# A change to a kernel

A Trainium2 kernel in Tile for eight cores. Each change is traced through the code before it is run; then its result is given, and at the end why.

## The inputs

From the reference program:

~~~python
D_MODEL = 2048
BATCH = 1
SEQ = 256
DEPTH = 1
GRID_W = 64
CTX_LEN = 256
HEAD_DIM = 128
N_HEADS = D_MODEL // HEAD_DIM
N_KV_HEADS = N_HEADS // 4
WINDOW = 128
BLOCK = 128
C_CONV = D_MODEL
CONV_K = 31
FFN_HIDDEN = -(-8 * D_MODEL // (3 * 256)) * 256
ROPE_BASE = 10000.0
ALPHA = (2.0 * DEPTH) ** 0.25
BETA = (8.0 * DEPTH) ** -0.25
EPS = 1e-6
NEG_INF = -1e30
Q_COLS = N_HEADS * HEAD_DIM
KV_COLS = N_KV_HEADS * HEAD_DIM
OFF_K = Q_COLS
OFF_V = OFF_K + KV_COLS
OFF_GLU = OFF_V + KV_COLS
OFF_GATE = OFF_GLU + 2 * C_CONV
IN_COLS = OFF_GATE + 2 * D_MODEL
kernel_name = 'hybrid_gqa_conformer_dit_layer'
_first_inputs = setup_float32
_narrow_inputs = setup_float32
~~~

The reference program's inputs, by name, type and shape, before any split over the cores:

~~~text
x: bfloat16 [1, 256, 2048]
c: bfloat16 [1, 2048]
ctx: bfloat16 [1, 256, 2048]
c_ctx: bfloat16 [2048]
w_mod: bfloat16 [1, 2048, 12288]
b_mod: bfloat16 [1, 12288]
w_in: bfloat16 [1, 2048, 11264]
attn_sink: bfloat16 [1, 16]
conv_w: bfloat16 [1, 31, 2048]
conv_b: bfloat16 [1, 2048]
conv_norm_g: bfloat16 [1, 2048]
conv_norm_b: bfloat16 [1, 2048]
w_attn_proj: bfloat16 [1, 2048, 2048]
w_conv_proj: bfloat16 [1, 2048, 2048]
w_out: bfloat16 [1, 2048, 2048]
ln1_g: bfloat16 [1, 2048]
ln1_b: bfloat16 [1, 2048]
w_ffn_in: bfloat16 [1, 2048, 11264]
w_ffn_out: bfloat16 [1, 5632, 2048]
ln2_g: bfloat16 [1, 2048]
ln2_b: bfloat16 [1, 2048]
~~~

## The kernel

This version passes the check below.

~~~python
from contextlib import ExitStack
import numpy as np
import concourse.bass as bass
from concourse import mybir
BF = mybir.dt.bfloat16
F32 = mybir.dt.float32
ACT = mybir.ActivationFunctionType
ALU = mybir.AluOpType
AX = mybir.AxisListType
G8 = [list(range(8))]
M8 = ("core_a", "core_b", "hbm")
D = 2048
EPS = 1e-6
ALPHA = 2.0 ** 0.25
SCALE = 128 ** -0.5
FH = 5632
HL = 704
def input_shard_spec():
    return {
        "conv_w": (None, None, M8),
        "conv_b": (None, M8),
        "conv_norm_g": (None, M8),
        "conv_norm_b": (None, M8),
        "ln1_g": (None, M8),
        "ln1_b": (None, M8),
        "ln2_g": (None, M8),
        "ln2_b": (None, M8),
        "attn_sink": (None, M8),
        "w_attn_proj": (None, None, M8),
        "w_conv_proj": (None, None, M8),
        "w_out": (None, None, M8),
        "w_ffn_out": (None, None, M8),
    }
def _tables():
    rows = 256 // 64
    row = np.repeat(np.arange(rows), 64).astype(np.float32)
    col = np.tile(np.arange(64), rows).astype(np.float32)
    inv = (10000.0 ** (-np.arange(32, dtype=np.float32) / 32)).astype(np.float32)
    ar = row[None, :] * inv[:, None]
    ac = col[None, :] * inv[:, None]
    ang = np.concatenate([ar, ar, ac, ac], axis=0)
    eye = np.eye(128, dtype=np.float32)
    rot = np.zeros((128, 128), np.float32)
    for base in (0, 64):
        for i in range(32):
            rot[base + 32 + i, base + i] = -1.0
            rot[base + i, base + 32 + i] = 1.0
    i = np.arange(128)[:, None]
    j = np.arange(128)[None, :]
    m0 = np.where(j <= i, 0.0, -1e30)
    m1 = np.where(j >= i, 0.0, -1e30)
    kv = np.concatenate([np.concatenate([np.cos(ang), np.sin(ang)], axis=1),
                         np.concatenate([np.ones_like(ang), np.zeros_like(ang)], axis=1)], axis=0)
    return np.concatenate([np.cos(ang), np.sin(ang), eye, rot, m0, m1], axis=1).astype(np.float32), kv.astype(np.float32)
def kernel(tc, ins, outs):
    nc = tc.nc
    out = outs[0]
    pe, dve, act, pool, sp = nc.tensor, nc.vector, nc.scalar, nc.gpsimd, nc.sync
    tabs = _tables()
    table = nc.inline_tensor(tabs[0], name="const_table")
    kv_table = nc.inline_tensor(tabs[1], name="kv_table")
    with ExitStack() as es:
        cst = es.enter_context(tc.sbuf_pool(name="cst", bufs=1))
        wp = es.enter_context(tc.sbuf_pool(name="wp", bufs=49))
        big = es.enter_context(tc.sbuf_pool(name="big", bufs=7))
        wk = es.enter_context(tc.sbuf_pool(name="wk", bufs=2))
        ps = es.enter_context(tc.psum_pool(name="ps", bufs=1))
        es.enter_context(tc.manual_schedule())
        def pmm(shape=(128, 512), dt=F32):
            return ps.tile(list(shape), dt, name="mm", tag="mm", bufs=6)
        def ptp(shape=(128, 1024), dt=BF):
            return ps.tile(list(shape), dt, name="tp", tag="tp", bufs=2)
        def slot(shape):
            return big.tile(list(shape), BF, name="slot", tag="slot")
        def f1k(shape=(128, 256)):
            return wk.tile(list(shape), F32, name="f1k", tag="f1k", bufs=8)
        def m1k(shape, dt=BF):
            return wk.tile(list(shape), dt, name="m1k", tag="m1k", bufs=7)
        def b1k(shape):
            return wk.tile(list(shape), BF, name="b1k", tag="b1k", bufs=6)
        stream = []
        depth = [4]
        def sync_dep(i, on):
            tc.add_manual_dep(i.ins, on.ins.name,
                              mybir.DependencyInfo(mybir.DependencyClass.Sync, mybir.DependencyReason.DATA),
                              reason="bounded DMA queue")
        def sload(dst, src, after=None):
            i = sp.dma_start(out=dst, in_=src)
            if len(stream) >= depth[0]:
                sync_dep(i, stream[-depth[0]])
            if after is not None:
                sync_dep(i, after)
            stream.append(i)
        W_raw = []
        def piece():
            return wp.tile([128, 1024], BF, name="wpc", tag="wpc")
        def load_cols(src, off, ncol, kper=4, nk=16, after=None):
            r = []
            for j in range(0, nk, kper):
                v = piece()[:, 0:kper * ncol].rearrange("p (k c) -> p k c", c=ncol)
                sload(v, src.rearrange("(k p) c -> p k c", p=128)[:, j:j + kper, off], (after or {}).get(j // kper))
                r.append(v)
            W_raw.append(r)
            return lambda k, c0, c1: r[k // kper][:, k % kper, c0:c1]
        xx, cc_ = slot((128, 2, D)), slot((128, 2, D))
        x_t = [xx[:, 0, :], xx[:, 1, :]]
        c_t = [cc_[:, 0, :], cc_[:, 1, :]]
        sload(x_t[0], ins["x"][0, 0:128, :])
        sload(x_t[1], ins["x"][0, 128:256, :])
        eye_t = cst.tile([128, 128], BF, name="eye")
        eye = eye_t[:]
        dve.memset(eye, 0.0)
        rowc = cst.tile([32, 128], BF, name="rowc")
        pool.dma_start(out=rowc[0:16, :], in_=ins["c"][0, :].rearrange("(j p) -> j p", p=128))
        pool.dma_start(out=rowc[16:32, :], in_=ins["c_ctx"].rearrange("(j p) -> j p", p=128))
        pool.affine_select(out=eye, in_=eye, pattern=[[-1, 128]], compare_op=ALU.not_equal, fill=1.0, base=0, channel_multiplier=1)
        tab = cst.tile([128, 1024], BF, name="tab")
        nh = cst.tile([128, 2], F32, name="nh")
        dve.memset(nh[:], -0.5)
        warm = cst.tile([128, 2], F32, name="warm")
        act.activation(warm[:], nh[:], ACT.Tanh)
        pid = sp.partition_id()
        wmod, win = ins["w_mod"][0], ins["w_in"][0]
        c256 = pid * 256
        W = {}
        W["sh1"] = load_cols(wmod, bass.ds(c256, 256), 256)
        W["sc1"] = load_cols(wmod, bass.ds(c256 + 2048, 256), 256)
        rows = cst.tile([128, 128], BF, name="rows")
        dve.memset(rows[:], 0.0)
        bm = ins["b_mod"][0, :].rearrange("(s c) -> s c", s=6)
        ppid = pool.partition_id()
        for j in range(2):
            pool.dma_start(out=rows[j:10:2, :], in_=bm[0:5, bass.ds(ppid * 256 + j * 128, 128)])
        for i in range(2):
            pool.dma_start(out=rows[20 + 31 * i:51 + 31 * i, :], in_=ins["conv_w"][0, :, i * 128:(i + 1) * 128])
        tabk = cst.tile([128, 512], BF, name="tabk")
        rows2 = cst.tile([10, 128], BF, name="rows2")
        cosT, sinT = tab[:, 0:256], tab[:, 256:512]
        rot = tab[:, 640:768]
        masks = [tab[:, 768:896], tab[:, 896:1024]]
        ones_c = cst.tile([128, 1], BF, name="ones_c")
        dve.memset(ones_c[:], 1.0)
        ones8 = cst.tile([8, 1], F32, name="ones8")
        dve.memset(ones8[:], 1.0 / D)
        ones32 = cst.tile([128, 128], F32, name="ones32")
        dve.memset(ones32[:], 1.0)
        upad = cst.tile([128, 2, 288], BF, name="upad")
        dve.memset(upad[:], 0.0)
        hall_ = [slot((128, 8, 512)) for _ in range(2)]
        def hl(k, a, b):
            return hall_[k // 8][:, k % 8, a:b]
        def ln_stats(t, mid=None):
            st = wk.tile([128, 4, 6], F32, name="bst")
            for s in range(4):
                dve.bn_stats(st[:, s, :], t[:, s * 512:(s + 1) * 512])
                if s == 1 and mid is not None:
                    mid()
            mv = wk.tile([128, 2], F32, name="bmv")
            dve.bn_aggr(mv[:], st[:].rearrange("p a b -> p (a b)"))
            rs = wk.tile([128, 1], F32, name="brs")
            dve.tensor_scalar(mv[:, 1:2], mv[:, 1:2], EPS, None, ALU.add)
            pool.tensor_tensor(rs[:], mv[:, 1:2], nh[:, 0:1], ALU.pow)
            return mv, rs
        def ln_norm(t, mv, rs):
            dve.tensor_scalar(t, t, mv[:, 0:1], rs[:], ALU.subtract, ALU.mult)
        def tr_group(tiles, jg):
            p = ptp()
            pv = p[:].rearrange("p (j t) -> p j t", j=4)
            for tb in range(2):
                for jj in range(4):
                    pe.transpose(pv[:, jj, tb * 128:(tb + 1) * 128], tiles[tb][:, (jg * 4 + jj) * 128:(jg * 4 + jj + 1) * 128], eye)
            return pv
        s0 = ln_stats(x_t[0])
        ptc = ptp((128, 32))
        pe.transpose(ptc[:], rowc[:], eye[0:32, 0:32])
        cv_ = cst.tile([128, 32], F32, name="cvec")
        dve.tensor_copy(cv_[:], ptc[:])
        th = cst.tile([128, 32], F32, name="th")
        act.activation(th[:], cv_[:], ACT.Tanh, scale=0.5)
        ptr = ptp((128, 128))
        silu = cst.tile([128, 2, 16], BF, name="silu")
        vt = cst.tile([128, 128], F32, name="vt")
        hw = cst.tile([128, 62], F32, name="hw")
        def mid():
            ln_norm(x_t[0], *s0)
            dve.scalar_tensor_tensor(th[:], th[:], 1.0, cv_[:], ALU.add, ALU.mult)
            dve.tensor_scalar(silu[:].rearrange("p a b -> p (a b)"), th[:], 0.5, None, ALU.mult)
            pe.transpose(ptr[:], rows[:], eye)
            dve.tensor_copy(vt[:], ptr[:])
            dve.tensor_scalar(hw[:], vt[:, 20:82], 0.5, None, ALU.mult)
        s1 = ln_stats(x_t[1], mid)
        ln_norm(x_t[1], *s1)
        diag = [slot((128, 31, 128)) for _ in range(2)]
        dq = [(i, t_) for i in range(2) for t_ in range(31)]
        def mk_diag(eng, n):
            for _ in range(min(n, len(dq))):
                i, t_ = dq.pop(0)
                d, sc = diag[i][:, t_, :], hw[:, 31 * i + t_:31 * i + t_ + 1]
                if eng is act:
                    act.activation(d, eye, ACT.Copy, scale=sc)
                else:
                    eng.tensor_scalar(d, eye, sc, None, ALU.mult)
        mk_diag(act, 9)
        pm = pmm((128, 4, 2))
        def mod_mv(c0, w, k0, k1):
            for k in range(k0, k1):
                for i in range(2):
                    pe.matmul(pm[:, c0 + i, :], lhsT=w(k, i * 128, i * 128 + 128), rhs=silu[:, :, k],
                              start=(k == 0 and c0 == 0 and i == 0), stop=(k == 15 and c0 == 2 and i == 1))
        mod_mv(0, W["sh1"], 0, 16)
        mod_mv(2, W["sc1"], 0, 16)
        xpv = [tr_group(x_t, 0), tr_group(x_t, 1)]
        modm = cst.tile([128, 4, 2], F32, name="modm")
        for v_ in range(2):
            dve.tensor_tensor(modm[:, 0:2, v_], pm[:, 0:2, v_], vt[:, 0:2], ALU.add)
            mready = dve.scalar_tensor_tensor(modm[:, 2:4, v_], pm[:, 2:4, v_], 1.0, vt[:, 2:4], ALU.add, ALU.add)
        moda = cst.tile([128, 8, 8], F32, name="moda")
        def bcast(cc, sem, every, mine, pat="R p f -> S p R f"):
            inc = cc.remote_dma_broadcast_einops(every, mine, remote_sem=sem, repeat=pat)
            cc.wait_inc(sem, inc, acquire=[every])
        with tc.collective(replica_groups=G8, shared_outs=[moda[:]], sems=1) as cc:
            bcast(cc, cc.sems[0], moda[:], modm[:].rearrange("p a b -> p (a b)"))
        mk_diag(act, 9)
        mk_diag(dve, 10)
        pool.dma_start(out=tab[:], in_=table[:])
        pool.dma_start(out=tabk[:], in_=kv_table[bass.ds((ppid % 2) * 128, 128), :])
        for n, nm in enumerate(("conv_b", "conv_norm_g", "conv_norm_b", "ln1_g", "ln1_b")):
            pool.dma_start(out=rows2[2 * n:2 * n + 2, :], in_=ins[nm][0, :].rearrange("(j p) -> j p", p=128))
        xo = cst.tile([128, 2, 256], BF, name="xo")
        for tb in range(2):
            pool.dma_start(out=xo[:, tb, :], in_=x_t[tb][:, bass.ds(ppid * 256, 256)])
        sink = cst.tile([128, 2], BF, name="sink")
        pool.dma_start(out=sink[:], in_=ins["attn_sink"][0:1, :].to_broadcast([128, 2]))
        fvec = cst.tile([128, 5, 256], BF, name="fvec")
        for n, nm in enumerate(("ln2_g", "ln2_b", "ln1_g", "ln1_b")):
            pool.dma_start(out=fvec[:, n, :], in_=ins[nm][0:1, :].to_broadcast([128, 256]))
        pool.dma_start(out=fvec[:, 4, :], in_=bm[5:6, bass.ds(ppid * 256, 256)].to_broadcast([128, 256]))
        glu_w = {"gt": [], "a": []}
        for j in range(4):
            for nm, off in (("gt", 5120), ("a", 3072)):
                v = piece()[:].rearrange("p (k c) -> p k c", c=256)
                sload(v, win.rearrange("(k p) c -> p k c", p=128)[:, 4 * j:4 * j + 4, bass.ds(c256 + off, 256)],
                      mready if (j == 1 and nm == "gt") else None)
                glu_w[nm].append(v)
        W["gt"] = lambda k, c0, c1: glu_w["gt"][k // 4][:, k % 4, c0:c1]
        W["a"] = lambda k, c0, c1: glu_w["a"][k // 4][:, k % 4, c0:c1]
        W["q"] = load_cols(win, bass.ds(c256, 256), 256)
        sload(c_t[0], ins["ctx"][0, 0:128, :])
        sload(c_t[1], ins["ctx"][0, 128:256, :])
        W["kv"] = load_cols(win, bass.ds((pid // 2) * 128 + (pid % 2) * 512 + 2048, 128), 128, kper=8)
        W["ga"] = load_cols(win, bass.ds(c256 + 7168, 256), 256)
        W["gc"] = load_cols(win, bass.ds(c256 + 9216, 256), 256)
        W["wc"] = load_cols(ins["w_conv_proj"][0], slice(0, 256), 256)
        W["wa"] = load_cols(ins["w_attn_proj"][0], slice(0, 256), 256)
        W["g1"] = load_cols(wmod, bass.ds(c256 + 4096, 256), 256)
        W["sc2"] = load_cols(wmod, bass.ds(c256 + 8192, 256), 256)
        W["sh2"] = load_cols(wmod, bass.ds(c256 + 6144, 256), 256)
        wfi = ins["w_ffn_in"][0]
        W["g2"] = load_cols(wmod, bass.ds(c256 + 10240, 256), 256)
        W["wo"] = load_cols(ins["w_out"][0], slice(0, 256), 256)
        W["fg0"] = load_cols(wfi, bass.ds(pid * HL, 256), 256)
        W["fu0"] = load_cols(wfi, bass.ds(pid * HL + FH, 256), 256)
        W["fg1"] = load_cols(wfi, bass.ds(pid * HL + 256, 448), 448, kper=2)
        W["fu1"] = load_cols(wfi, bass.ds(pid * HL + (FH + 256), 448), 448, kper=2)
        fg1_p, fu1_p = W_raw[-2:]
        wfo = ins["w_ffn_out"][0].rearrange("(r h) c -> r h c", r=8)
        WO = {}
        for ch in range(2):
            for rp in range(4):
                v = piece()[:].rearrange("p (r t c) -> p r t c", r=2, t=2)
                for rr in range(2):
                    sload(v[:, rr], wfo[2 * rp + rr, ch * 256:(ch + 1) * 256, :].rearrange("(t p) c -> p t c", p=128))
                    for tt in range(2):
                        WO[(2 * rp + rr, 2 * ch + tt)] = v[:, rr, tt, :]
        for rq in range(2):
            v = piece()[:].rearrange("p (r c) -> p r c", r=4)
            sload(v, wfo[4 * rq:4 * rq + 4, 512:640, :].rearrange("r p c -> p r c"))
            for rr in range(4):
                WO[(4 * rq + rr, 4)] = v[:, rr, :]
        v = piece()[:].rearrange("p (r c) -> p r c", r=4)
        for par in range(2):
            sload(v[64 * par:64 * par + 64], wfo[par:8:2, 640:704, :].rearrange("r p c -> p r c"))
        for q in range(4):
            WO[(q, 5)] = v[:, q, :]
        def mod_one(eng, dst, src, k, v_):
            R, i = k // 2, k % 2
            sc = moda[:, R, (2 + i) * 2 + v_:(2 + i) * 2 + v_ + 1]
            sh = moda[:, R, i * 2 + v_:i * 2 + v_ + 1]
            if eng is act:
                act.activation(dst, src, ACT.Identity, bias=sh, scale=sc)
            else:
                dve.tensor_scalar(dst, src, sc, sh, ALU.mult, ALU.add)
        def mod_group(pv, jg, v_):
            for jj in range(4):
                k = jg * 4 + jj
                mod_one(act if jg % 2 else dve, hl(k, v_ * 256, v_ * 256 + 256), pv[:, jj, :], k, v_)
        def proj(dst, w, c0, rhs, nk=16):
            for k in range(nk):
                pe.matmul(dst, lhsT=w(k, c0, c0 + 128), rhs=rhs(k), start=(k == 0), stop=(k == nk - 1))
        hx = lambda k: hl(k, 0, 256)
        pgs = [pmm() for _ in range(4)]
        def glu(k0, k1):
            for k in range(k0, k1):
                for n in range(4):
                    pe.matmul(pgs[n][:, 0:256], lhsT=W["gt" if n < 2 else "a"](k, (n % 2) * 128, (n % 2) * 128 + 128), rhs=hx(k),
                              start=(k == 0), stop=(k == 15))
        mod_group(xpv[0], 0, 0)
        mod_group(xpv[1], 1, 0)
        glu(0, 4)
        xpv.append(tr_group(x_t, 2))
        mod_group(xpv[2], 2, 0)
        glu(4, 8)
        xpv.append(tr_group(x_t, 3))
        mod_group(xpv[3], 3, 0)
        glu(8, 16)
        mk_diag(dve, 62)
        eye32 = cst.tile([128, 128], F32, name="eye32")
        dve.tensor_copy(eye32[:], eye)
        for i in range(2):
            tg = f1k()
            act.activation(tg[:], pgs[i][:, 0:256], ACT.Tanh, scale=0.5)
            dve.scalar_tensor_tensor(upad[:, i, 15:271], tg[:], 1.0, pgs[2 + i][:, 0:256], ALU.add, ALU.mult)
        ptr2 = ptp((128, 10))
        pe.transpose(ptr2[:], rows2[:], eye[0:10, 0:10])
        dve.tensor_copy(vt[:, 10:20], ptr2[:])
        half = cst.tile([128, 4], F32, name="half")
        dve.tensor_scalar(half[:], vt[:, 12:16], 0.5, None, ALU.mult)
        pxo = ptp((128, 2, 256))
        for i in range(2):
            for tb in range(2):
                pe.transpose(pxo[:, i, tb * 128:(tb + 1) * 128], xo[:, tb, i * 128:(i + 1) * 128], eye)
        xa = cst.tile([128, 2, 256], F32, name="xa")
        act.activation(xa[:], pxo[:], ACT.Copy, scale=ALPHA)
        qT = m1k([128, 2, 256])
        vs = m1k([128, 4, 128])
        y = m1k([128, 2, 256])
        ysq = m1k([128, 2, 256])
        def rope_in(src, cos=cosT, sin=sinT):
            t1, t2 = b1k((128, 256)), b1k((128, 256))
            dve.tensor_tensor(t1[:], src, cos, ALU.mult)
            dve.tensor_tensor(t2[:], src, sin, ALU.mult)
            return t1, t2
        def rope_out(dst, t1, t2):
            pr = pmm()
            pe.matmul(pr[:, 0:256], lhsT=eye, rhs=t1[:], start=True, stop=False)
            pe.matmul(pr[:, 0:256], lhsT=rot, rhs=t2[:], start=False, stop=True)
            act.copy(dst, pr[:, 0:256])
        def conv(i):
            pc = pmm()
            for t_ in range(31):
                pe.matmul(pc[:, 0:256], lhsT=diag[i][:, t_, :], rhs=upad[:, i, t_:t_ + 256], start=(t_ == 0), stop=(t_ == 30))
            act.activation(y[:, i, :], pc[:, 0:256], ACT.Identity, bias=vt[:, 10 + i:11 + i])
            act.activation(ysq[:, i, :], y[:, i, :], ACT.Square)
        def ln_stats_act(t):
            junk = slot((128, D))
            sq = wk.tile([128, 2], F32, name="asq")
            act.activation(junk[:], t, ACT.Identity, accum_out=sq[:, 0:1])
            act.activation(junk[:], t, ACT.Square, accum_out=sq[:, 1:2])
            return sq
        def ln_fin_act(sq):
            mv = wk.tile([128, 3], F32, name="amv")
            rs = wk.tile([128, 1], F32, name="ars")
            dve.tensor_scalar(mv[:, 0:2], sq[:], 1.0 / D, None, ALU.mult)
            dve.tensor_tensor(mv[:, 2:3], mv[:, 0:1], mv[:, 0:1], ALU.mult)
            dve.tensor_tensor(mv[:, 1:2], mv[:, 1:2], mv[:, 2:3], ALU.subtract)
            dve.tensor_scalar(mv[:, 1:2], mv[:, 1:2], 0.0, EPS, ALU.max, ALU.add)
            pool.tensor_tensor(rs[:], mv[:, 1:2], nh[:, 0:1], ALU.pow)
            return mv, rs
        pq = pmm()
        proj(pq[:, 0:256], W["q"], 0, hx)
        rq0 = rope_in(pq[:, 0:256])
        asq = ln_stats_act(c_t[0])
        conv(0)
        sc1 = ln_stats(c_t[1])
        sc0 = ln_fin_act(asq)
        ln_norm(c_t[1], *sc1)
        ln_norm(c_t[0], *sc0)
        rope_out(qT[:, 0, :], *rq0)
        cve = cst.tile([8, 512], F32, name="cve")
        conv_all, attn_buf = slot((128, 8, 512)), slot((128, 2, 8, 256))
        attn_all = [attn_buf[:, h] for h in range(2)]
        m_buf = slot((128, 2, 8, 256))
        m_all = [m_buf[:, b] for b in range(2)]
        kv_all = slot((128, 8, 512))
        cc1_cm = tc.collective(replica_groups=G8, shared_outs=[cve[:], kv_all[:], conv_all[:], attn_all[0], attn_all[1], m_all[0], m_all[1]], sems=7)
        cc1 = cc1_cm.__enter__()
        mine_ = cst.tile([1, 512], F32, name="mine")
        def stats_send(cc, sem, ev, yb, sqb, n, off=0):
            pst = pmm((1, 512))
            for i in range(2):
                pe.matmul(pst[:, 0:n], lhsT=ones_c[:], rhs=yb(i), start=(i == 0), stop=(i == 1))
            for i in range(2):
                pe.matmul(pst[:, n:2 * n], lhsT=ones_c[:], rhs=sqb(i), start=(i == 0), stop=(i == 1))
            mine = mine_[:, off:off + 2 * n]
            dve.tensor_copy(mine, pst[:, 0:2 * n])
            bcast(cc, sem, ev, mine, "R p f -> S (R p) f")
        def stats_cols(ev, nb, nm, pst=None, off=0):
            pst = pst or pmm((128, 4))
            for kind in range(2):
                for b in range(nb):
                    c = off + kind * nb + b
                    pe.matmul(pst[:, c:c + 1], lhsT=ev[:, (kind * nb + b) * 128:(kind * nb + b + 1) * 128], rhs=ones8[:],
                              start=True, stop=True)
            sv = cst.tile([128, 4, nb], F32, name=nm)
            svf = sv[:].rearrange("p a b -> p (a b)")
            dve.tensor_copy(svf[:, 0:2 * nb], pst[:, off:off + 2 * nb])
            dve.tensor_tensor(sv[:, 2, :], sv[:, 0, :], sv[:, 0, :], ALU.mult)
            dve.tensor_tensor(sv[:, 1, :], sv[:, 1, :], sv[:, 2, :], ALU.subtract)
            dve.tensor_scalar(sv[:, 1, :], sv[:, 1, :], 0.0, EPS, ALU.max, ALU.add)
            pool.tensor_tensor(sv[:, 3, :], sv[:, 1, :], nh[:, 0:nb], ALU.pow)
            return sv
        def stats_rd(sv, nb, rd=None):
            dve.scalar_tensor_tensor(sv[:, 2, :], sv[:, 0, :], -1.0, sv[:, 3, :], ALU.mult, ALU.mult)
            rd = (wk.tile([128, 512], F32, name="rd", tag="rd", bufs=1)[:] if rd is None else rd).rearrange("p (a b t) -> p a b t", a=2, b=nb)
            for b in range(nb):
                dve.tensor_scalar(rd[:, 0, b, :], eye32[:], sv[:, 3, b:b + 1], None, ALU.mult)
                dve.tensor_scalar(rd[:, 1, b, :], eye32[:], sv[:, 2, b:b + 1], None, ALU.mult)
            return rd
        def stats_bc(rd, nb, pb=None):
            pb = pmm()[:] if pb is None else pb
            pe.matmul(pb[:, 0:256 * nb], lhsT=ones32[:], rhs=rd.rearrange("p a b t -> p (a b t)"), start=True, stop=True)
            return pb
        tga = cst.tile([128, 2, 2, 256], BF, name="tga")
        def gate(gi, g, i):
            pg = pmm()
            proj(pg[:, 0:256], W[g], i * 128, hx)
            act.activation(tga[:, gi, i, :], pg[:, 0:256], ACT.Tanh, scale=0.5)
        pq = pmm()
        proj(pq[:, 0:256], W["q"], 128, hx)
        cpv = [tr_group(c_t, 0), tr_group(c_t, 1)]
        mod_group(cpv[0], 0, 1)
        mod_group(cpv[1], 1, 1)
        cpv.append(tr_group(c_t, 2))
        cpv.append(tr_group(c_t, 3))
        mod_group(cpv[2], 2, 1)
        mod_group(cpv[3], 3, 1)
        rq1 = rope_in(pq[:, 0:256])
        pk = pmm()
        proj(pk[:], W["kv"], 0, lambda k: hl(k, 0, 512))
        kvt = m1k([128, 512])
        act.copy(kvt[:, 256:512], pk[:, 256:512])
        rk = rope_in(pk[:, 0:256], tabk[:, 0:256], tabk[:, 256:512])
        conv(1)
        rope_out(kvt[:, 0:256], *rk)
        bcast(cc1, cc1.sems[1], kv_all[:], kvt[:])
        rope_out(qT[:, 1, :], *rq1)
        gate(0, "ga", 0)
        stats_send(cc1, cc1.sems[0], cve[:], lambda i: y[:, i, :], lambda i: ysq[:, i, :], 256)
        gate(0, "ga", 1)
        sinkf = cst.tile([128, 4], F32, name="sinkf")
        dve.tensor_copy(sinkf[:, 0:2], sink[:])
        dve.tensor_scalar(sinkf[:, 2:4], sinkf[:, 0:2], -1.0, None, ALU.mult)
        sm = cst.tile([128, 4, 4], F32, name="sm")
        kv2 = wk.tile([128, 2, 512], BF, name="kv2", bufs=1)
        dpid = dve.partition_id()
        dve.tensor_copy(kv2[:], kv_all[:, bass.ds((dpid // 2) * 2, 2), :])
        kT, vT = kv2[:, 0, :], kv2[:, 1, :]
        pvt = ptp((128, 4, 128))
        def scores(h, b):
            pss = pmm()
            pe.matmul(pss[:], lhsT=qT[:, h, b * 128:(b + 1) * 128], rhs=kT, start=True, stop=False)
            o = 128 if b == 0 else 0
            pe.matmul(pss[:, o:o + 128], lhsT=eye, rhs=masks[b], start=False, stop=True)
            mx = wk.tile([128, 4], F32, name="mx", bufs=4)
            dve.reduce_max(mx[:, 0:1], pss[:], axis=AX.X)
            dve.tensor_scalar(mx[:, 1:2], mx[:, 0:1], -SCALE, sinkf[:, 2 + h:3 + h], ALU.mult, ALU.min)
            pb_ = b1k((128, 512))
            j = h * 2 + b
            act.activation(pb_[:], pss[:], ACT.Exp, bias=mx[:, 1:2], scale=SCALE, accum_out=sm[:, 0, j:j + 1])
            act.activation(sm[:, 1, j:j + 1], sinkf[:, h:h + 1], ACT.Exp, bias=mx[:, 1:2])
            return pb_
        def soft(pbs):
            dve.tensor_tensor(sm[:, 2, :], sm[:, 0, :], sm[:, 1, :], ALU.add)
            dve.reciprocal(sm[:, 3, :], sm[:, 2, :])
            for j, pb_ in enumerate(pbs):
                dve.tensor_scalar(pb_[:], pb_[:], sm[:, 3, j:j + 1], None, ALU.mult)
        def ptrans(pT, b, pb_):
            pt_ = ptp((128, 4, 128))
            for kb in range(4):
                pe.transpose(pt_[:, kb, :], pb_[:, kb * 128:(kb + 1) * 128], eye)
            act.copy(pT[:, :, b * 128:(b + 1) * 128], pt_[:])
        def av(h):
            po = pmm()
            for kb in range(4):
                pe.matmul(po[:, 0:256], lhsT=vs[:, kb, :], rhs=pTs[h][:, kb, :], start=(kb == 0), stop=(kb == 3))
            dve.tensor_copy(attn[:, h, :], po[:, 0:256])
        def gview(t, b):
            return lambda k: t[:, k // 2, (k % 2) * 256 + b * 128:(k % 2) * 256 + b * 128 + 128]
        m1s = []
        def wc_half(b):
            pc = pmm((128, 2, 128))
            for i in range(2):
                proj(pc[:, i, :], W["wc"], i * 128, gview(conv_all, b))
            m1 = f1k((128, 2, 128))
            m1s.append(m1)
            return pc
        def wc_end(b, pc):
            dve.scalar_tensor_tensor(m1s[b][:], tga[:, 1, :, b * 128:b * 128 + 128], 1.0, pc[:], ALU.add, ALU.mult)
        attn = m1k([128, 2, 256])
        pTs = [wk.tile([128, 4, 256], BF, name="pT", bufs=2) for h in range(2)]
        S = {(h, b): scores(h, b) for h in range(2) for b in range(2)}
        mv2 = cst.tile([128, 10], F32, name="mv2")
        def modvec(s):
            p = pmm((128, 2))
            for i in range(2):
                for k in range(16):
                    pe.matmul(p[:, i:i + 1], lhsT=W[s](k, i * 128, i * 128 + 128), rhs=silu[:, 0, k:k + 1], start=(k == 0), stop=(k == 15))
            return p
        pg1 = modvec("g1")
        svc = stats_cols(cve, 2, "svc")
        for kb in range(4):
            pe.transpose(pvt[:, kb, :], vT[:, kb * 128:(kb + 1) * 128], eye)
        act.copy(vs[:], pvt[:])
        dve.tensor_tensor(mv2[:, 0:2], pg1[:], vt[:, 4:6], ALU.add)
        soft([S[h, b] for h in range(2) for b in range(2)])
        rdc = stats_rd(svc, 2)
        dve.tensor_scalar(mv2[:, 0:2], mv2[:, 0:2], 0.5, None, ALU.mult)
        gate(1, "gc", 0)
        for b in range(2):
            ptrans(pTs[0], b, S[0, b])
        rmc = stats_bc(rdc, 2)
        gate(1, "gc", 1)
        cs = m1k([128, 2, 256])
        ns, t3 = [f1k() for i in range(2)], [f1k() for i in range(2)]
        for i in range(2):
            dve.tensor_tensor(ns[i][:], y[:, i, :], rmc[:, 0:256], ALU.mult)
        for i in range(2):
            dve.tensor_tensor(ns[i][:], ns[i][:], rmc[:, 256:512], ALU.add)
        for i in range(2):
            dve.tensor_scalar(ns[i][:], ns[i][:], half[:, i:i + 1], half[:, 2 + i:3 + i], ALU.mult, ALU.add)
            act.activation(t3[i][:], ns[i][:], ACT.Tanh)
        for i in range(2):
            dve.scalar_tensor_tensor(cs[:, i, :], t3[i][:], 1.0, ns[i][:], ALU.add, ALU.mult)
        bcast(cc1, cc1.sems[2], conv_all[:], cs[:].rearrange("p a b -> p (a b)"))
        av(0)
        bcast(cc1, cc1.sems[3], attn_all[0], attn[:, 0, :])
        for b in range(2):
            ptrans(pTs[1], b, S[1, b])
        psc = modvec("sc2")
        av(1)
        bcast(cc1, cc1.sems[4], attn_all[1], attn[:, 1, :])
        dve.scalar_tensor_tensor(mv2[:, 2:4], psc[:], 1.0, vt[:, 8:10], ALU.add, ALU.add)
        fcat = slot((128, 16, 256))
        silub, remc = fcat[:, :, 0:128], fcat[:, :, 128:256]
        dve.tensor_copy(silub, silu[:, 0, :].rearrange("p (k o) -> p k o", o=1).to_broadcast([128, 16, 128]))
        psh = modvec("sh2")
        dve.tensor_tensor(mv2[:, 6:8], mv2[:, 2:4], vt[:, 16:18], ALU.mult)
        dve.tensor_tensor(mv2[:, 8:10], mv2[:, 2:4], vt[:, 18:20], ALU.mult)
        dve.tensor_tensor(mv2[:, 4:6], psh[:], vt[:, 6:8], ALU.add)
        dve.tensor_tensor(mv2[:, 8:10], mv2[:, 8:10], mv2[:, 4:6], ALU.add)
        hb = [cst.tile([128, 2, 130 - 2 * b], BF, name=f"hb{b}") for b in range(2)]
        dve.tensor_copy(hb[0][:, :, 128:130], mv2[:, 6:10].rearrange("p (v i) -> p i v", v=2))
        def hview(t, n=128):
            return lambda k: t[:, k // 2, (k % 2) * n:(k % 2) * n + n]
        for b in range(2):
            wc_end(b, wc_half(b))
            pa = pmm((128, 2, 128))
            for h in range(2):
                for i in range(2):
                    for R in range(8):
                        pe.matmul(pa[:, i, :], lhsT=W["wa"](2 * R + h, i * 128, i * 128 + 128), rhs=attn_all[h][:, R, b * 128:(b + 1) * 128],
                                  start=(h == 0 and i == 0 and R == 0), stop=(h == 1 and i == 1 and R == 7))
            m2 = f1k((128, 2, 128))
            dve.scalar_tensor_tensor(m2[:], tga[:, 0, :, b * 128:b * 128 + 128], 1.0, pa[:], ALU.add, ALU.mult)
            m = b1k((128, 2, 128))
            dve.tensor_tensor(m[:], m1s[b][:], m2[:], ALU.add)
            bcast(cc1, cc1.sems[5 + b], m_all[b], m[:].rearrange("p a b -> p (a b)"))
        cc1_cm.__exit__(None, None, None)
        zev = [cve[:, b * 256:b * 256 + 256] for b in range(2)]
        h2_buf = slot((128, 8, 516))
        h2_all = [h2_buf[:, :, 0:260], h2_buf[:, :, 260:516]]
        hid_all = []
        for s in range(3):
            t = slot((128, 2, 8, 256))
            hid_all.append([t[:, b] for b in range(2)])
        sta = [cst.tile([128, 8, 6], F32, name=f"fsta{b}") for b in range(2)]
        ya_buf = slot((128, 2, 8, 256))
        ya_t = [ya_buf[:, b] for b in range(2)]
        shared = [t[:] for t in sta] + zev + h2_all + [hid_all[s][b] for b in range(2) for s in range(3)] + ya_t
        cc2_cm = tc.collective(replica_groups=G8, shared_outs=shared, sems=14)
        cc2 = cc2_cm.__enter__()
        sem2 = iter(cc2.sems)
        z = [m1k([128, 2, 128], F32) for b in range(2)]
        def w_out(b):
            po = pmm((128, 2, 128))
            for i in range(2):
                proj(po[:, i, :], W["wo"], i * 128, hview(m_all[b]))
            for i in range(2):
                dve.scalar_tensor_tensor(z[b][:, i, :], po[:, i, :], mv2[:, i:i + 1], xa[:, i, b * 128:b * 128 + 128], ALU.mult, ALU.add)
                if b == 0:
                    dve.tensor_scalar(hb[b][:, i, 0:128], z[b][:, i, :], mv2[:, 6 + i:7 + i], None, ALU.mult)
            if b == 0:
                bcast(cc2, next(sem2), h2_all[b], hb[b][:].rearrange("p a b -> p (a b)"))
            zb, zq = b1k((128, 2, 128)), b1k((128, 2, 128))
            act.activation(zq[:], z[b][:], ACT.Square)
            act.copy(zb[:], z[b][:])
            return zb, zq
        def z_stats(b, zb, zq):
            stats_send(cc2, next(sem2), zev[b], lambda i: zb[:, i, :], lambda i: zq[:, i, :], 128, b * 256)
        zA = w_out(0)
        pg2 = pmm()
        for k in range(16):
            pe.matmul(pg2[:, 0:256], lhsT=silub[:, k, :], rhs=W["g2"](k, 0, 256), start=(k == 0), stop=(k == 15))
        z_stats(0, *zA)
        g2b = m1k([128, 256], F32)
        dve.tensor_tensor(g2b[:], pg2[:, 0:256], fvec[:, 4, :], ALU.add)
        dve.tensor_scalar(g2b[:], g2b[:], 0.5, None, ALU.mult)
        zB = w_out(1)
        px = pmm((128, 2, 256))
        for i in range(2):
            pe.transpose(px[:, 0, i * 128:(i + 1) * 128], z[0][:, i, :], eye32[:])
        z_stats(1, *zB)
        for i in range(2):
            pe.transpose(px[:, 1, i * 128:(i + 1) * 128], z[1][:, i, :], eye32[:])
        xnt = cst.tile([128, 2, 256], F32, name="xnt")
        act.copy(xnt[:], px[:])
        svz, rmb = [], []
        def ln1_stats(b, pst):
            sv = stats_cols(zev[b], 1, f"svz{b}", pst, 2 * b)
            svz.append(sv)
            return stats_rd(sv, 1, rdt[:, b * 256:b * 256 + 256])
        def ln1_xn(b):
            dve.tensor_scalar(xnt[:, b, :], xnt[:, b, :], svz[b][:, 0, :], svz[b][:, 3, :], ALU.subtract, ALU.mult)
            dve.tensor_tensor(xnt[:, b, :], xnt[:, b, :], fvec[:, 2, :], ALU.mult)
            dve.tensor_tensor(xnt[:, b, :], xnt[:, b, :], fvec[:, 3, :], ALU.add)
            dve.tensor_scalar(xnt[:, b, :], xnt[:, b, :], ALPHA, None, ALU.mult)
        comb = [m1k([128, 4, 128]) for b in range(2)]
        uv = cst.tile([128, 11, 2], F32, name="uv")
        IDX = {(s, g): (s * 4 + g * 2) for s in range(2) for g in range(2)}
        def uv_copy(p, j, ni):
            dve.tensor_copy(uv[:, j:j + ni, :], p[:, :, 128:130])
            c = f1k((128, ni, 128))
            for i in range(ni):
                act.activation(c[:, i, :], rmb[0][:, 1, :], ACT.Identity, scale=uv[:, j + i, 0:1], bias=uv[:, j + i, 1:2])
            return c
        def corr_mul(p, ni):
            o = f1k((128, ni, 128))
            R = rmb[0][:, 0:1, :]
            dve.tensor_tensor(o[:], p[:, :, 0:128], R.to_broadcast([128, ni, 128]) if ni > 1 else R, ALU.mult)
            return o
        def corr(ps_, js, ni):
            cs_ = [uv_copy(p, j, ni) for p, j in zip(ps_, js)]
            os_ = [corr_mul(p, ni) for p in ps_]
            for o, c in zip(os_, cs_):
                dve.tensor_tensor(o[:], o[:], c[:], ALU.add)
            return os_
        def glu_out(dst, g, u, shape):
            t6 = f1k(shape)
            act.activation(t6[:], g, ACT.Tanh, scale=0.5)
            a = f1k(shape)
            dve.scalar_tensor_tensor(a[:], t6[:], 1.0, g, ALU.add, ALU.mult)
            dve.tensor_tensor(dst, a[:], u, ALU.mult)
        def hid_send(s, b, hid):
            bcast(cc2, next(sem2), hid_all[s][b], hid[:].rearrange("p a b -> p (a b)"))
        def ffn_mm(b, s):
            n = 130 if b == 0 else 128
            hv = hview(h2_all[b], n)
            pg, pu = pmm((128, 2, n)), pmm((128, 2, n))
            for nm, p in (("fg", pg), ("fu", pu)):
                for i in range(2):
                    proj(p[:, i, :], W[nm + str(s)], i * 128, hv)
                yield pg, pu
        def ffn_fin(b, s, pg, pu):
            hid = b1k((128, 2, 128))
            if b == 0:
                pg, pu = corr((pg, pu), (s * 4, s * 4 + 2), 2)
            glu_out(hid[:], pg[:], pu[:], (128, 2, 128))
            hid_send(s, b, hid)
        def ffn_rem(b):
            n = 130 if b == 0 else 128
            hv = hview(h2_all[b], n)
            hid = b1k((128, 2, 128))
            pr, pg, pu = pmm((128, 1, n)), pmm((128, 1, n)), pmm((128, 1, n))
            proj(pr[:, 0, :], lambda k, c0, c1: remc[:, k, c0:c1], 0, hv)
            proj(pg[:, 0, :], W["fg1"], 256, hv)
            proj(pu[:, 0, :], W["fu1"], 256, hv)
            yield
            if b == 0:
                pr, pg, pu = corr((pr, pg, pu), (10, 8, 9), 1)
            ur = f1k((64, 1, 128))
            dve.tensor_copy(ur[:], pr[64:128])
            glu_out(hid[0:64, 1:2, :], pr[0:64], ur[:], (64, 1, 128))
            dve.tensor_copy(hid[64:128, 1, :], hid[0:64, 1, :])
            glu_out(hid[:, 0:1, :], pg[:], pu[:], (128, 1, 128))
            hid_send(2, b, hid)
            yield
        f00 = list(ffn_mm(0, 0))[1]
        pst, pbc = pmm((128, 4)), pmm((128, 2, 256))
        rdt = wk.tile([128, 512], F32, name="rd", tag="rd", bufs=1)
        rdA = ln1_stats(0, pst)
        rdB = ln1_stats(1, pst)
        g01 = ffn_mm(0, 1)
        next(g01)
        pbA = stats_bc(rdA, 1, pbc[:, 0, :])
        rm = m1k([128, 2, 128], F32)
        act.copy(rm[:].rearrange("p a b -> p (a b)"), pbA)
        rmb.append(rm)
        pbB = stats_bc(rdB, 1, pbc[:, 1, :])
        f01 = next(g01)
        rB = lambda n: pbB[:, n * 128:n * 128 + 128].rearrange("p (o t) -> p o t", o=1).to_broadcast([128, 2, 128])
        zn = f1k((128, 2, 128))
        dve.tensor_tensor(zn[:], z[1][:], rB(0), ALU.mult)
        dve.tensor_tensor(zn[:], zn[:], rB(1), ALU.add)
        for i in range(2):
            dve.tensor_scalar(hb[1][:, i, :], zn[:, i, :], mv2[:, 6 + i:7 + i], mv2[:, 8 + i:9 + i], ALU.mult, ALU.add)
        bcast(cc2, next(sem2), h2_all[1], hb[1][:].rearrange("p a b -> p (a b)"))
        for j in range(8):
            dve.tensor_copy(remc[:, 2 * j:2 * j + 2, 0:64], fg1_p[j][:, :, 384:448])
            dve.tensor_copy(remc[:, 2 * j:2 * j + 2, 64:128], fu1_p[j][:, :, 384:448])
        ffn_fin(0, 0, *f00)
        r0 = ffn_rem(0)
        next(r0)
        ffn_fin(0, 1, *f01)
        next(r0)
        f10 = list(ffn_mm(1, 0))[1]
        ffn_fin(1, 0, *f10)
        r1 = ffn_rem(1)
        next(r1)
        next(r1)
        f11 = list(ffn_mm(1, 1))[1]
        ffn_fin(1, 1, *f11)
        for b in range(2):
            ln1_xn(b)
        def combine(b):
            hp = hid_all[2][b].rearrange("p (q two) f -> p q two f", two=2)
            dve.tensor_copy(comb[b][0:64], hp[0:64, :, 0, 128:256])
            dve.tensor_copy(comb[b][64:128], hp[64:128, :, 1, 128:256])
        z2s = [f1k(), f1k()]
        ng = b1k((128, 256))
        dve.tensor_scalar(ng[:], fvec[:, 0, :], -1.0, None, ALU.mult)
        pfs = [pmm(), pmm()]
        left = [52 - 8, 52 - 8]
        def out_mm(b, l, r):
            left[b] -= 1
            pe.matmul(pfs[b][:, 0:256], lhsT=l, rhs=r, start=(left[b] == 43), stop=(left[b] == 0))
        def out_part(b, t_):
            for R in range(8):
                if t_ < 4:
                    out_mm(b, hid_all[t_ // 2][b][:, R, (t_ % 2) * 128:(t_ % 2) * 128 + 128], WO[(R, t_)])
                else:
                    out_mm(b, hid_all[2][b][:, R, 0:128], WO[(R, 4)])
        def out_comb(b):
            for q in range(4):
                out_mm(b, comb[b][:, q, :], WO[(q, 5)])
        def z2_stats(b):
            z2 = z2s[b]
            dve.tensor_tensor(z2[:], pfs[b][:, 0:256], g2b[:], ALU.mult)
            dve.tensor_tensor(z2[:], z2[:], xnt[:, b, :], ALU.add)
            st = wk.tile([128, 6], F32, name="fst")
            dve.bn_stats(st[:], z2[:])
            bcast(cc2, next(sem2), sta[b][:], st[:])
            dve.tensor_tensor(z2[:], z2[:], fvec[:, 0, :], ALU.mult)
        def ln2(b):
            mv = wk.tile([128, 4], F32, name="fmv")
            dve.bn_aggr(mv[:, 0:2], sta[b][:].rearrange("p a b -> p (a b)"))
            dve.tensor_scalar(mv[:, 1:2], mv[:, 1:2], EPS, None, ALU.add)
            pool.tensor_tensor(mv[:, 2:3], mv[:, 1:2], nh[:, 0:1], ALU.pow)
            dve.scalar_tensor_tensor(z2s[b][:], ng[:], mv[:, 0:1], z2s[b][:], ALU.mult, ALU.add)
            yo = b1k((128, 256))
            dve.scalar_tensor_tensor(yo[:], z2s[b][:], mv[:, 2:3], fvec[:, 1, :], ALU.mult, ALU.add)
            bcast(cc2, next(sem2), ya_t[b], yo[:])
            sp.dma_start(out=out[0, b * 128:(b + 1) * 128, :].rearrange("p (r c) -> p r c", r=8), in_=ya_t[b])
        for b in range(2):
            out_part(b, 0)
            out_part(b, 1)
            if b == 0:
                out_part(0, 4)
        out_part(1, 4)
        for b in range(2):
            combine(b)
            out_part(b, 2)
            out_part(b, 3)
            out_comb(b)
            z2_stats(b)
        ln2(0)
        ln2(1)
        cc2_cm.__exit__(None, None, None)
~~~

## The check

Each version is built for the chip and then run in the instruction-level simulator with its race detector on. The run must end, and the outputs must be finite and agree with the reference within bounds. A version can fail by a data race, a semaphore race, a deadlock, NaN or inf, wrong values, a read of memory that it has not written, or a refusal by the build. The simulator fills memory that was never written with NaN and refuses most reads of bytes that still belong to an earlier tile. Tile gives a tile its slot at its first write; tiles of one tag take their slots in the order in which the code first writes them, while other ready work may be reordered; a deadlock over slots is found when the kernel is built.

## Change 1, to the kernel above

~~~diff
--- before.py
+++ after.py
@@ -377,13 +377,22 @@
         ln_norm(c_t[0], *sc0)
         rope_out(qT[:, 0, :], *rq0)
         cve = cst.tile([8, 512], F32, name="cve")
-        conv_all, attn_buf = slot((128, 8, 512)), slot((128, 2, 8, 256))
+        h2_buf, attn_buf = slot((128, 8, 516)), slot((128, 2, 8, 256))
+        conv_all = h2_buf[:, :, 0:512]
         attn_all = [attn_buf[:, h] for h in range(2)]
         m_buf = slot((128, 2, 8, 256))
         m_all = [m_buf[:, b] for b in range(2)]
-        kv_all = slot((128, 8, 512))
-        cc1_cm = tc.collective(replica_groups=G8, shared_outs=[cve[:], kv_all[:], conv_all[:], attn_all[0], attn_all[1], m_all[0], m_all[1]], sems=7)
+        kv_buf = slot((128, 2, 8, 256))
+        kv_all = kv_buf[:].rearrange("p a r f -> p (a r f)").rearrange("p (r f) -> p r f", r=8)
+        zev = [cve[:, b * 256:b * 256 + 256] for b in range(2)]
+        h2_all = [h2_buf[:, :, 0:260], h2_buf[:, :, 260:516]]
+        hid_all = [[t[:, b] for b in range(2)] for t in (attn_buf, kv_buf, m_buf)]
+        sta = [cst.tile([128, 8, 6], F32, name=f"fsta{b}") for b in range(2)]
+        ya_flat = h2_buf[:].rearrange("p r f -> p (r f)")
+        ya_t = [ya_flat[:, b * 2048:b * 2048 + 2048].rearrange("p (r f) -> p r f", r=8) for b in range(2)]
+        cc1_cm = tc.collective(replica_groups=G8, shared_outs=[cve[:], kv_all, h2_buf[:], attn_all[0], attn_all[1], m_all[0], m_all[1]] + [t[:] for t in sta], sems=21)
         cc1 = cc1_cm.__enter__()
+        cc2, sem2 = cc1, iter(cc1.sems[7:])
         mine_ = cst.tile([1, 512], F32, name="mine")
         def stats_send(cc, sem, ev, yb, sqb, n, off=0):
             pst = pmm((1, 512))
@@ -442,7 +451,7 @@
         rk = rope_in(pk[:, 0:256], tabk[:, 0:256], tabk[:, 256:512])
         conv(1)
         rope_out(kvt[:, 0:256], *rk)
-        bcast(cc1, cc1.sems[1], kv_all[:], kvt[:])
+        bcast(cc1, cc1.sems[1], kv_all, kvt[:])
         rope_out(qT[:, 1, :], *rq1)
         gate(0, "ga", 0)
         stats_send(cc1, cc1.sems[0], cve[:], lambda i: y[:, i, :], lambda i: ysq[:, i, :], 256)
@@ -531,7 +540,7 @@
             act.activation(t3[i][:], ns[i][:], ACT.Tanh)
         for i in range(2):
             dve.scalar_tensor_tensor(cs[:, i, :], t3[i][:], 1.0, ns[i][:], ALU.add, ALU.mult)
-        bcast(cc1, cc1.sems[2], conv_all[:], cs[:].rearrange("p a b -> p (a b)"))
+        bcast(cc1, cc1.sems[2], conv_all, cs[:].rearrange("p a b -> p (a b)"))
         av(0)
         bcast(cc1, cc1.sems[3], attn_all[0], attn[:, 0, :])
         for b in range(2):
@@ -565,21 +574,6 @@
             m = b1k((128, 2, 128))
             dve.tensor_tensor(m[:], m1s[b][:], m2[:], ALU.add)
             bcast(cc1, cc1.sems[5 + b], m_all[b], m[:].rearrange("p a b -> p (a b)"))
-        cc1_cm.__exit__(None, None, None)
-        zev = [cve[:, b * 256:b * 256 + 256] for b in range(2)]
-        h2_buf = slot((128, 8, 516))
-        h2_all = [h2_buf[:, :, 0:260], h2_buf[:, :, 260:516]]
-        hid_all = []
-        for s in range(3):
-            t = slot((128, 2, 8, 256))
-            hid_all.append([t[:, b] for b in range(2)])
-        sta = [cst.tile([128, 8, 6], F32, name=f"fsta{b}") for b in range(2)]
-        ya_buf = slot((128, 2, 8, 256))
-        ya_t = [ya_buf[:, b] for b in range(2)]
-        shared = [t[:] for t in sta] + zev + h2_all + [hid_all[s][b] for b in range(2) for s in range(3)] + ya_t
-        cc2_cm = tc.collective(replica_groups=G8, shared_outs=shared, sems=14)
-        cc2 = cc2_cm.__enter__()
-        sem2 = iter(cc2.sems)
         z = [m1k([128, 2, 128], F32) for b in range(2)]
         def w_out(b):
             po = pmm((128, 2, 128))
@@ -774,4 +768,4 @@
             z2_stats(b)
         ln2(0)
         ln2(1)
-        cc2_cm.__exit__(None, None, None)
+        cc1_cm.__exit__(None, None, None)
~~~

### Trace

1. The diff, hunk by hunk.
 - Hunk 1: `conv_all` becomes columns 0:512 of `h2_buf` (128, 8, 516). `kv_all` becomes a flat view of `kv_buf`. `zev`, `h2_all`, `hid_all`, `sta` and `ya_t` are defined early. `hid_all[0..2]` lie on `attn_buf`, `kv_buf` and `m_buf`, and `ya_t` lies on `h2_buf`. One collective takes `sems=21`, with `cc2 = cc1` and `sem2 = iter(cc1.sems[7:])`.
 - Hunks 2 and 3: the `kv_all[:]` and `conv_all[:]` arguments lose `[:]`.
 - Hunk 4: the exit of cc1, the second set of tiles, and the entry of cc2 are removed.
 - Hunk 5: the exit at the end is now that of `cc1_cm`.

2. Shapes and bounds.
 - `kv_buf` holds 2·8·256 = 4096 elements per partition, and the view with r=8 gives f=512, so `kv_all[:, r, :]` matches `kvt` (128, 512).
 - `h2_buf` holds 8·516 = 4128 elements. `h2_all[0]` is 260 wide, matching `hb[0]` (2·130), and `h2_all[1]` is 256 wide, matching `hb[1]`.
 - `ya_t[1]` ends at 4096, which is below 4128. Each `ya_t[b]` row is 256 wide, matching `yo`.
 All destinations lie inside listed shared outputs, so the indices are sound.

3. Semaphores. Indices 0..6 serve kv, statistics, conv, attn and m.
 `next(sem2)` is called for h2[0], z[0], z[1] and h2[1] (4), six hid sends (10), two `sta` (12), and two `ya` (14). 7+14 = 21. Each is waited on once, so no wait can be met by another send's increment.

4. Slots of tag `slot` (7). Before the collective there are xx, cc_, two hall_, two diag and junk. First writes then come for kv_buf, h2_buf, attn_buf, m_buf and fcat: five. By fcat, xx, cc_, both diag and junk have had their last readers in program order (`tr_group(c_t, 3)` and `conv(1)` come before the kv send).
 Nothing is allocated later, where the former code took five more. The largest shape is still 8·516·2 = 8256 bytes. Space and the slot cycle close.

5. What the removed block carried. Entering cc2 was the place where cores agreed, for fresh shared outputs, that peers might write. Inside one collective, a remote write into an already used buffer needs another chain: the peer's last read must come before something the sender has waited for. Each overlay is tested for that chain, with sender A and receiver B.

6. `zev` on `cve`. Does A's `z_stats(0)` land while B runs `stats_cols(cve, 2, "svc")`? A's `w_out(0)` needs `m_all[0]` from B. B's m(0) needs `wc_half(0)`, which needs `conv_all`, including B's own `cs`. That needs `rmc`, then `rdc`, then `svc`, whose matmuls read `cve`. The read comes first, so this closes.

7. `hid_all[0][b]` on `attn_buf[:, b]`. B reads it last in the `pa` matmuls of b=1. A's `hid_send(0, 0, ...)` follows `ffn_mm(0, 0)`, which needs `h2_all[0]` from B. B's `hb[0]` needs B's `w_out(0)` matmuls, issued on the TensorEngine after `pa` of b=1. The Trainium skill's TensorE page states that matmuls start and end in program order, so the read is over. Closed for both halves.

8. `hid_all[1]` on `kv_buf`. The only reader is the `kv2` copy, which precedes all scores and hence every attn send. Closed.
 `hid_all[2][0]` on `m_buf[:, 0]`: B's `w_out(0)` reads it before B sends `hb[0]`, and A's send needs that. `hid_all[2][1]` on `m_buf[:, 1]`: A's r1 needs `h2_all[1]` from B, made from `z[1]` after B's `w_out(1)`. Closed.

9. `ya_t` on `h2_buf`. A sends `yo` for b=0 after `sta[0]` came from all cores. B's `sta[0]` needs `pfs[0]`, whose matmuls follow `ffn_mm(1, 1)`, the last reader of h2, in TensorE order. Closed.

10. `h2_all[1]`, columns 260:516, over `conv_all`. A's `hb[1]` needs `rdB`, from `zev[1]`, which has B's `z_stats(1)`, made after B's `w_out(1)`. B's `wc_half(1)` is earlier on the TensorEngine. Closed.

11. `h2_all[0]`, columns 0:260, over `conv_all`. The reads are `t[:, k // 2, (k % 2) * 256 + b * 128 : ... + 128]`.
 - First trip, b=0, k=0: columns 0:128 of row 0. b=0, k=1: columns 256:384.
 - Trip b=1, k=0: columns 128:256 of row 0. Middle, k=8: columns 128:256 of row 4. Last, k=15: columns 384:512 of row 7.
 Every even k of b=1 reads columns 128:256, inside 0:260. Does A write them before B has read them?

12. On B, the order is `wc_half(0)`, `pa` for b=0, m(0), `bcast(cc1, cc1.sems[5], m_all[0], ...)`, then `wc_half(1)`. So B's m(0) can leave before B's b=1 matmuls have read `conv_all`.
 On A, `w_out(0)` reads `hview(m_all[0])`, which needs only semaphore 5. A's TensorEngine order puts it after A's own `wc_half(1)`, which says nothing of B's. Then `bcast(cc2, next(sem2), h2_all[0], ...)` goes out to B. Its data chain back to B ends at m(0).

13. Is there another line that orders it? B's m(1) does come after B's `wc_half(1)`, and `cc.wait_inc(cc1.sems[6], ...)` stands before the h2 send in A's text. It names `acquire=[m_all[1]]`; `w_out(0)` and `hb[0]` read no byte of `m_all[1]`. Whether that wait sits on the queue that issues the h2 broadcast is not printed, so it cannot be counted as an order. B's local tracking of its h2 wait against its conv reads holds only B's wait, not A's remote write. The former code had a separate `h2_buf` and a new collective between; both are gone.

14. Sources of sends. `mine_[:, 0:256]` is rewritten by `z_stats(0)` after the conv-statistics send, now with no exit between. Its reading by the DMA is a local dependency, and reused source tiles (`hid` under tag b1k) are treated alike inside one collective. No separate fault is shown.

15. Weighing. All overlays but one close through data received plus TensorE order. The `h2_all[0]` write over `conv_all` columns 128:256 is ordered with a peer's `wc_half(1)` by no printed data path; only an unprinted placement of the wait on semaphore 6 could order it. The forecast is a data race on `h2_buf` between a remote write and a peer's matmul read.

Verdict before the run: it fails with a data race (chance of passing: 30 in 100).

### Result

The version failed with a data race.

~~~text
concourse.bass_interp.WorkerRaceCondition: Worker process crashed during simulation: 1 (exit code 1), 2 (exit code 1), 3 (exit code 1), 4 (exit code 1), 5 (exit code 1), 6 (exit code 1), 7 (exit code 1), 8 (exit code 1)
Worker 1 raised bass_rust.RaceCondition: Multi-core race on slot_769: prior op issued by core 0, current op issued by core 4 (detected on core 0)
WRITE(slot_769) without proper synchronization with prior op READ(slot_769) which is core 0 PE instruction #1213, but this WRITE is only synchronized with core 0 PE instructions through #1163.
Prior Instruction I-1345 :  PE Matmult out=[dt.float32@mm_1320_set+128:[[256, 128], [1, 128]]] in=[dt.bfloat16@slot_769_set+2192:[[4128, 128], [1, 128]], dt.bfloat16@wpc_395_set+128:[[1024, 128], [1, 128]]] start_tensor_calc=False stop_tensor_calc=False tile_size=(128, 128) tile_position=(0, 0) ldweights=False  layer=timed_kernel
Current Instruction I-1433 :  PL RemoteDMABroadcastHostgenTriggerAnt wait:S[DVE_88]>=169 out=[dt.bfloat16@slot_769_set:[[4128, 128], [516, 8], [1, 260]]] in=[dt.bfloat16@hb0_1243_set:[[260, 128], [1, 260]]] contiguous_bytes=520 remote_sem=109 remote_sem_name=collective_8_88 local_sem_update=SyncUpdate(sync_type='semaphore', id=144, ant_name='DMAHOSTGEN2_88', update_mode='sem-add-imm', update_value=16, update_reg=None) src_stride_d=0 src_stride_i=262144 src_stride_j=0 dst_stride_s=1032 dst_stride_i=262144 dst_stride_j=0 dim_i=128 dim_j=1 dst_shared=False cce=0 cce_dtype=0 replica_group_size=8 p [cut]
Prior Instruction Traceback:
File "kernel.py", line 565, in kernel
wc_end(b, wc_half(b))
File "kernel.py", line 502, in wc_half
proj(pc[:, i, :], W["wc"], i * 128, gview(conv_all, b))
File "kernel.py", line 299, in proj
pe.matmul(dst, lhsT=w(k, c0, c0 + 128), rhs=rhs(k), start=(k == 0), stop=(k == nk - 1))
~~~

## Trying a fix

Steps 11 and 12 found it: core 0's PE #1213 reads `slot_769` at 2192 = 4·516+128, row 4 of `conv_all` in `wc_half(1)`; core 4's I-1433 writes `h2_all[0]`, ordered only through #1163. Both `wc_half` calls must precede the m(0) send, which the sender awaits.

~~~diff
--- before.py
+++ after.py
@@ -562,6 +562,7 @@
         def hview(t, n=128):
             return lambda k: t[:, k // 2, (k % 2) * n:(k % 2) * n + n]
+        pcs = [wc_half(b) for b in range(2)]
         for b in range(2):
-            wc_end(b, wc_half(b))
+            wc_end(b, pcs[b])
             pa = pmm((128, 2, 128))
             for h in range(2):
~~~

Each core's m(0) now follows its `pa` matmuls, which follow both `wc_half` groups on the TensorEngine, so every h2 sender has waited for all reads of `conv_all`. Two `pc` and two `pa` tiles fit six `mm` buffers, and `m1s` keeps its order. The overlays of steps 6 to 10 still close. The remaining risk is a later fault hidden so far, such as one in the reuse of `mine_` or in the 21 semaphores. Chance of passing: 83 in 100.

The patched version passed the check.

The run confirms the cure: the patched version passed with every overlay kept, though it was not run on a chip. It gives up `wc_half(1)` overlapping the send of m(0), since those matmuls now come before `pa` of b=0. The word "must" in the try's cause is too strong: the rule also holds if `h2_all[0]` lies on a buffer whose last read already precedes m(0).

## Why change 1 failed

The message states the rule: a peer's write must be synchronized with the receiver's earlier read. Data received from that receiver gives such an order only when the receiver sent it after the read. The `cc.wait_inc` on semaphore 6 acquires only `m_all[1]` and by default executes nothing, so it does not hold the send into `h2_all[0]`. In the first kernel `h2_buf` was a separate tile in a second collective. On a chip the write comes two remote transfers and `w_out(0)` after m(0), so the read is probably over by then, but nothing orders the two.

The trace in hindsight. Steps 11 and 12 decided it, and they hold. Step 13 left the place of the wait on semaphore 6 open; it is settled that `cc.wait_inc` executes nothing here and holds this core's later accesses of `m_all[1]`, of which the `h2_all[0]` send is none, so it does not order the `h2_all[0]` send. Step 5's claim that entering cc2 made the cores agree rested on unprinted behaviour. Step 14 found no separate fault in the reuse of `mine_`, and the run bears it out: the patched version keeps that reuse in the one collective and passes. It also keeps all the overlays of steps 6 to 10, and its run raised no race on them.

To carry over. When a remote buffer is overlaid on an earlier one inside one collective, check that the writer's send waits for something that comes after every receiver's last read, such as data which that receiver sent after it; a declared wait on a buffer that the send does not depend on by default executes nothing and gives no such order.
